# A change to a kernel

A Trainium2 kernel in raw Bass. Each change is traced through the code before it is run; then its result is given, and at the end why.

## The inputs

From the reference program:

~~~python
D_MODEL = 1024
BATCH = 1
SEQ = 512
DEPTH = 1
SB_HEADS = 16
SB_HEAD_DIM = 64
SB_WIDTH = SB_HEADS * SB_HEAD_DIM
RET_HEADS = 4
RET_QK_DIM = 256
RET_V_DIM = 2 * RET_QK_DIM
RET_QK_WIDTH = RET_HEADS * RET_QK_DIM
RET_V_WIDTH = RET_HEADS * RET_V_DIM
N_BRANCH = 2
BLOCK = 128
D_FF = -(-8 * D_MODEL // (3 * 256)) * 256
ROPE_BASE = 10000.0
EPS = 1e-6
N_MOD = 6
IN_SPLITS = (SB_WIDTH, 2 * SB_WIDTH, 3 * SB_WIDTH,
             3 * SB_WIDTH + RET_QK_WIDTH,
             3 * SB_WIDTH + 2 * RET_QK_WIDTH,
             3 * SB_WIDTH + 2 * RET_QK_WIDTH + RET_V_WIDTH,
             3 * SB_WIDTH + 2 * RET_QK_WIDTH + 2 * RET_V_WIDTH)
IN_WIDTH = 3 * SB_WIDTH + 2 * RET_QK_WIDTH + 2 * RET_V_WIDTH + N_BRANCH * D_MODEL
MEM_LEN = 256
MIX_WIDTH = D_MODEL
GDN_HEADS = 4
GDN_HEAD_DIM = 128
GDN_WIDTH = GDN_HEADS * GDN_HEAD_DIM
CFM_WIDTH = MIX_WIDTH - GDN_WIDTH
GDN_SHORT_CONV = 4
CHUNK = 64
CFM_KERNEL = 31
XATTN_HEADS = 4
D_FF_2 = 2816
FFN_CONV = 3
def setup_inputs(seed=0):
    out = dict(first_inputs(seed))
    for name, value in second_inputs(seed + 1).items():
        if name != "x":
            out[name + "_2"] = value
    return out
def setup_inputs(seed=0):
    import zlib
    import numpy as np
    out = dict(_drawn_inputs(seed))
    spreads = {}
    factors = {'g_norm1': 3.233,
     'b_branch': 8.0,
     'g_norm2': 3.221,
     'cfm_ln_b_2': 4.643,
     'ffn_conv_b_2': 3.966,
     'cfm_dw_b_2': 2.728}
    for name, (base, spread) in spreads.items():
        noise = np.random.default_rng([zlib.crc32(name.encode()), seed]).standard_normal(out[name].shape)
        drawn = base * np.exp(spread * noise) if base else spread * noise
        out[name] = jnp.asarray(drawn.astype(out[name].dtype))
    for name, factor in factors.items():
        out[name] = (out[name] * factor).astype(out[name].dtype)
    return out
~~~

## The kernel

This version passes the check below. Parts that the changes do not touch are left out, as marked.

~~~python
from contextlib import ExitStack, contextmanager
import numpy as np
import concourse.bass as bass
from concourse import mybir
F32 = mybir.dt.float32
F32R = mybir.dt.float32r
BF16 = mybir.dt.bfloat16
ALU = mybir.AluOpType
ACT = mybir.ActivationFunctionType
AX = mybir.AxisListType
P = 128
D = 1024
KT = D // P
T = 512
# ... lines 15 to 18 left out
AHEAD = RING - 1
# ... lines 20 to 24 left out
D_FF = 2816
FT = D_FF // P
# ... lines 27 to 32 left out
CONV_F = 3
# ... lines 34 to 44 left out
class At:
    def __init__(self, c, i=None, m=0):
        self.c, self.i, self.m = c, i, m
    def __add__(self, k):
        return At(self.c + k, self.i, self.m)
    def val(self):
        return self.c if self.i is None else self.i * self.m + self.c
    def slot(self, n):
        assert self.m % n == 0
        return self.c % n
    def div(self, n):
        assert self.m % n == 0
        return At(self.c // n, self.i, self.m // n)
# ... lines 58 to 60 left out
    def own(self, ins):
        ins.then_inc(self.sem, 1)
        self.at = self.at + 1
        self.eng.wait_ge(self.sem, self.at.val())
    def next(self, n=1):
        self.at = self.at + n
        self.eng.wait_ge(self.sem, self.at.val())
# ... lines 68 to 70 left out
def loop(eng, n, counts):
    start = [c.at.c for c, _ in counts]
    with eng.Fori(0, n) as i:
        for (c, per), s in zip(counts, start):
            c.at = At(s, i, per)
        yield i
        for (c, per), s in zip(counts, start):
            assert c.at.c == s + per, (str(c.sem), c.at.c - s, per)
    for (c, per), s in zip(counts, start):
        c.at = At(s + n * per)
PHASES = [
    ("sb_v", 8), ("sb_qk", 24), ("sb_out", 8), ("ret", 64), ("merge", 8), ("out", 8),
    ("ff_in", 44), ("ff_out", 24),
    ("gdn_in", 28), ("mix_out", 8), ("kv", 16), ("xq", 8), ("xo", 8), ("up", 44), ("down", 24),
# ... lines 85 to 91 stand in the diff
LEVELS = 7
COLS = [
    ("c", 8), ("b_ada", 48), ("g_norm1", 8), ("b_branch", 16), ("g_norm2", 8), ("g_final", 8),
    ("norm_g", 48), ("mem_g", 8), ("gdn_conv", 3 * GDN_H * CONV_G), ("cfm_conv", CFM_T * CONV_C), ("cfm_b", CFM_T),
    ("ln_g", CFM_T), ("ln_b", CFM_T), ("gdn_g", 1), ("a_log", 1), ("dt_bias", 1),
    ("ff_conv", 2 * FT * CONV_F), ("ff_conv_b", 2 * FT),
# ... lines 98 to 104 left out
U0, N_UNITS = starts(PHASES)
T0, _ = starts(TILES)
C0, N_COLS = starts(COLS)
# ... lines 108 to 129 left out
def build_program(nc, dram):
    ctx = ExitStack()
    with ctx:
# ... lines 133 to 148 left out
        x_hi = fixed("x_hi", (P, KT, T), F32R)
        x_lo = fixed("x_lo", (P, KT, T), F32R)
        cols = fixed("cols", (P, N_COLS))
# ... lines 152 to 171 left out
        tn = fixed("tn", (P, 2, T))
# ... lines 173 to 180 left out
        gate_t = tn
# ... lines 182 to 207 left out
        (ht, h_hi, h_lo), _ = overlay(
            over, ("ht", (P, 2, T), F32), ("h_hi", (P, FT, T), F32R), ("h_lo", (P, FT, T), F32R))
# ... lines 210 to 223 left out
        def product(m):
            return [sqacc[:], sqt[:], tn[:, 0, :], tn[:, 1, :], late[:, 0, :], late[:, 1, :], late[:, 2, :],
# ... lines 226 to 237 left out
        ht2 = sqt
        (g_hi, g_lo), _ = overlay(over, ("g_hi", (P, FT, T), F32R), ("g_lo", (P, FT, T), F32R))
        (yv2,), _ = overlay(x_at, ("yv2", (P, KT, T), F32))
        acc = ctx.enter_context(nc.psum_tensor("acc", [P, 2 * T], F32))
        aux = ctx.enter_context(nc.psum_tensor("aux", [P, 6 * T], F32))
        rs = aux[:, 5 * T:6 * T]
        def bank(t):
# ... lines 245 to 251 stand in the diff
        hi_ready, lo_ready, unit_used = sem("hi_ready"), sem("lo_ready"), sem("unit_used")
        acc_free = [sem("acc_free0"), sem("acc_free1")]
        S = {n: sem(n) for n in (
            "dve_step", "act_step", "pool_step",
            "decay_free", "decay_loaded", "consts_loaded", "x_loaded", "tables_loaded", "consts_ready", "stored",
            "ada0_loaded0", "ada0_loaded1", "ada0_loaded2", "ada0_loaded3", "ada1_loaded", "ada_used",
# ... lines 258 to 264 left out
            "resid_ready", "hidden_f", "hidden_hi", "hidden",
            "xg_ready", "xc_ready", "on_hi", "mem_loaded", "nega_ready", "ab_ready", "gb_ready", "gb_turned", "gbt_ready", "gc_done", "egc_ready", "gc_seen",
            "logits_ready", "scaled", "tap_made", "conv_ready", "kvq_ready", "gsq_ready", "gstat_done", "groot_ready", "k_normed", "q_normed",
            "cfin_ready", "gc_row", "egr_ready", "gc_masked", "dec_ready", "beta_row", "kb_ready",
            "kk_done", "xt_ready", "x_turned", "x_first", "kv_turned", "kv_token", "zz_done", "zs_ready",
            "xz_done", "x_upd", "x_new", "qk_done", "at_ready", "wt_done", "nwt_ready", "vnew_done", "vnew_ready", "o_done",
            "o_ready", "s_done", "s_ready", "qe_ready", "cf_pool", "cf_dve", "cfsum_done", "cfc_ready", "cfsq_ready",
# ... lines 272 to 278 stand in the diff
        block = ctx.enter_context(nc.Block())
        @block.sync
        def _(sp_):
            def load(u):
                s = u.slot(RING)
                if u.i is not None or u.c >= RING:
                    sp_.wait_ge(lo_ready, (u + (1 - RING)).val())
                if u.i is None:
                    src = dram["weights"][u.c]
                else:
                    src = dram["weights"][bass.ds(u.val(), 1), :, :].rearrange("a p n -> (a p) n")
                sp_.dma_start(raw[s][:], src).then_inc(raw_loaded[s], 16)
            sp_.dma_start(cols[:], dram["cols"]).then_inc(S["consts_loaded"], 16)
# ... lines 292 to 301 left out
            def load_units(first, end):
                with sp_.Fori(0, (end - first) // 4) as i:
# ... lines 304 to 309 left out
            with sp_.Fori(0, RET_H) as i:
                for j in range(16):
                    if 6 <= j < 14:
                        n = At(2 * KT + j - 6, i, 8)
                        sp_.wait_ge(S["ada_used"], n.val())
                        sp_.dma_start(ada1[:], dram["ada"][bass.ds(n.val(), 1), :, :]
                                      .rearrange("a p n -> (a p) n")).then_inc(S["ada1_loaded"], 16)
                    load(At(U0["ret"] + j, i, 16))
                    if j == 3:
                        sp_.wait_ge(S["decay_free"], i + 1)
                        sp_.dma_start(decay[:], dram["tables"][:, bass.ds(i * T + 2 * T, T)]
# ... lines 321 to 331 left out
        def _(pool):
            step = Count(pool, S["pool_step"])
            rsq, used = Count(pool, S["rsq_ready"]), Count(pool, S["rsq_used"])
            def add_square(k):
                rsq.next()
                if k:
                    used.own(nc.gpsimd.tensor_tensor(sqacc[:], sqacc[:], tn[:, k % 2, :], ALU.add))
                if k == KT - 1:
                    pool.sem_inc(S["sq_ready"], 1)
# ... lines 341 to 344 left out
            def split_lo(u):
                s = u.slot(RING)
                pool.wait_ge(hi_ready, (u + 1).val())
                nc.gpsimd.tensor_tensor(w_lo[s][:], raw[s][:], w_hi[s][:].bitcast(F32),
                                        ALU.subtract).then_inc(lo_ready, 1)
            def split_units(first, end):
                with pool.Fori(0, (end - first) // RING) as i:
# ... lines 352 to 372 left out
            pool.sem_inc(S["cf_pool"], 1)
# ... lines 374 to 381 left out
            split_units(U0["kv"] + RING, U0["up"])
            split_units(U0["up"], NU)
        @block.scalar
        def _(act):
# ... lines 386 to 389 left out
            def split_hi(u):
                if u.i is None and u.c >= NU:
                    return
                s = u.slot(RING)
                act.wait_ge(raw_loaded[s], (u.div(RING).val() + 1) * 16)
                if u.i is not None or u.c >= RING:
                    act.wait_ge(unit_used, (u + (1 - RING)).val())
                f(w_hi[s][:], raw[s][:]).then_inc(hi_ready, 1)
# ... lines 398 to 403 left out
            def norm_hi(shift):
                for k in range(KT):
                    own["normed"].next()
                    own["norm_hi"].own(f(x_hi[:, k, :], tn[:, k % 2, :], ACT.Identity,
                                         bias=mod[:, shift * KT + k:shift * KT + k + 1]))
            def square_tile(k):
                if k >= 3:
                    own["rsq_used"].next()
                own["rsq_ready"].own(f(tn[:, k % 2, :] if k else sqacc[:], resid[:, k, :], ACT.Square))
            def scaled_tile(k, gain):
                own["res_ready"].next()
                own["norm_hi"].own(f(x_hi[:, k, :], resid[:, k, :], scale=gain[:, k:k + 1]))
# ... lines 416 to 431 left out
            for half in range(2):
                for j in range(4):
                    split_hi(At(4 * half + j + AHEAD))
                act.wait_ge(unit_used, 4 * half + 4)
# ... lines 436 to 440 left out
            def qk_tile(u, t, dst, scale):
                split_hi(u + AHEAD)
                act.wait_ge(unit_used, (u + 1).val())
# ... lines 444 to 446 left out
            def pair(p):
# ... lines 448 to 478 left out
                act.wait_ge(unit_used, (u + 1).val())
                step.own(f(gates[:, p, :], bank(t), ACT.Identity, bias=cols[:, C0["b_branch"] + p:C0["b_branch"] + p + 1]))
                nc.scalar.sem_inc(acc_free[t.slot(2)], 1)
# ... lines 482 to 489 left out
            with loop(act, RET_H, [(own["rv_ready"], 4), (own["tile_done"], 8), (own["oraw_ready"], 4),
# ... lines 491 to 495 left out
                act.wait_ge(unit_used, (u0 + 8).val())
                for b in range(NB):
                    own["rv_ready"].own(f(rv[:, b, :], aux[:, (2 + b) * T:(3 + b) * T]))
                def gate(e):
                    split_hi(u0 + 8 + e + AHEAD)
                    act.wait_ge(unit_used, (u0 + 8 + e + 1).val())
                    own["gate_ready"].own(f(gate_t[:, e % 2, :], bank(At(e)), ACT.Silu))
                    nc.scalar.sem_inc(acc_free[e % 2], 1)
# ... lines 504 to 508 left out
                for e in range(RET_VT):
                    own["tile_done"].next()
                    own["oraw_ready"].own(f(oraw[:, e, :], bank(At(e))))
                    nc.scalar.sem_inc(acc_free[e % 2], 1)
# ... lines 513 to 522 left out
            with loop(act, 2, [(own["gate_ready"], 4), (own["merged_f"], 4), (own["merged_hi"], 4)]) as i:
                for n in range(4):
                    u = At(U0["merge"] + n, i, 4)
                    split_hi(u + AHEAD)
                    act.wait_ge(unit_used, (u + 1).val())
                    own["gate_ready"].own(f(gate_t[:, n % 2, :], bank(At(n)), ACT.Sigmoid,
                                            bias=cols[:, bass.ds(i * 4 + (C0["b_branch"] + KT + n), 1)]))
                    nc.scalar.sem_inc(acc_free[n % 2], 1)
# ... lines 531 to 538 left out
            with loop(act, FT // 2, [(own["gate_ready"], 2), (own["hidden_f"], 2), (own["hidden_hi"], 2)]) as i:
                for n in range(2):
                    u, t = At(U0["ff_in"] + 2 * n, i, 4), At(2 * n)
                    split_hi(u + AHEAD)
                    act.wait_ge(unit_used, (u + 1).val())
                    own["gate_ready"].own(f(gate_t[:, n, :], bank(t), ACT.Silu))
                    nc.scalar.sem_inc(acc_free[t.slot(2)], 1)
# ... lines 546 to 566 left out
            def free(t):
                nc.scalar.sem_inc(acc_free[t.slot(2)], 1)
# ... lines 569 to 645 left out
            for c in range(NB):
                own["x_turned"].next()
                act.wait_ge(unit_used, U0["gdn_in"] + 28)
# ... lines 649 to 678 left out
            def output_hi(c):
                own["on_ready"].next()
                own["on_hi"].own(f(chunk(x_hi, c), chunk(vf, c)))
# ... lines 682 to 699 left out
            roots(bank(At(T0["mix_out"] + 1)), 1.0 / (CFM_T * P), bank(At(T0["mix_out"] + 1)), own["rs_ready"])
# ... lines 701 to 703 left out
            for k in range(CFM_T):
                own["cfn_ready"].next()
                step.own(f(cfy[:, k, :], cfy[:, k, :], ACT.Silu, bias=cols[:, C0["ln_b"] + k:C0["ln_b"] + k + 1]))
                own["norm_hi"].own(f(x_hi[:, GDN_H + k, :], cfy[:, k, :]))
# ... lines 708 to 723 left out
            for n in range(KT):
                u, t = At(U0["kv"] + n), At(T0["kv"] + n)
                split_hi(u + AHEAD)
                act.wait_ge(unit_used, (u + 1).val())
                own["km_ready"].own(f(kmt[:, n, :], bank(t)[:, 0:MEM]))
                free(t)
                if n:
                    scaled_tile(n - 1, norm_g[2])
            for half in range(2):
# ... lines 733 to 738 left out
                act.wait_ge(unit_used, U0["kv"] + 12 + 4 * half)
# ... lines 740 to 749 left out
            def turned(h):
                own["px_turned"].next()
                own["pxt_ready"].own(f(pxt[:, h % 2, :], aux[:, 4 * T:6 * T]))
            def values_hi(h):
                for d in range(2):
                    own["tile_done"].next()
                    own["xo_hi_ready"].own(f(xo_hi[:, 2 * h + d, :], bank(At(T0["xq"] + V_AT[2 * h + d]))))
# ... lines 757 to 778 left out
            split_hi(At(U0["up"] + AHEAD))
            root(1.0 / D)
            for k in range(KT):
                own["res_ready"].next()
                own["norm_hi"].own(f(x_hi[:, k, :], resid[:, k, :], scale=norm_g[4][:, k:k + 1]))
                own["rsq_ready"].own(f(yv_o[:, k, :], resid[:, k, :], ACT.Square))
            split_hi(At(U0["up"] + 4))
            split_hi(At(U0["up"] + 5))
            root(1.0 / D)
            split_hi(At(U0["up"] + 6))
            split_hi(At(U0["up"] + 7))
            def first_tap(m, src, n):
                own["scaled"].next()
                w = cols[:, bass.ds(n * CONV_F + (C0["ff_conv"] + CONV_F - 1), 1)]
                b = cols[:, bass.ds(n + C0["ff_conv_b"], 1)]
                own["conv0_ready"].own(f(tn[:, m, :], src, ACT.Identity, scale=w, bias=b))
            def gate_half():
                own["conv2_ready"].next()
                own["silu2_ready"].own(f(tn[:, 0, :], tn[:, 0, :], ACT.Silu))
            def hidden_half(n):
                own["conv2_ready"].next()
                own["hidden_f"].next()
# ... lines 801 to 824 stand in the diff
            root(1.0 / D)
        @block.vector
        def _(dve):
            own = {n: Count(dve, S[n]) for n in S}
            step = own["dve_step"]
            V = nc.vector
            def col(name, k):
                return cols[:, bass.ds(k + C0[name], 1)]
            def free(t):
                V.sem_inc(acc_free[t.slot(2)], 1)
            def at_tile(buf, k):
                return buf[:, bass.ds(k, 1), :].rearrange("p a n -> p (a n)")
# ... lines 837 to 839 left out
            def evict(dst, t, end=None):
                (end or step).own(V.tensor_tensor(dst, bank(t), rs_sb, ALU.mult))
                free(t)
# ... lines 843 to 869 left out
            step.own(V.tensor_tensor(mod[:, 0:2 * KT], aux[:, 4 * T:4 * T + 2 * KT],
                                     cols[:, C0["b_ada"]:C0["b_ada"] + 2 * KT], ALU.add))
            step.own(V.scalar_tensor_tensor(gain1[:], mod[:, KT:2 * KT], 1.0,
                                            cols[:, C0["g_norm1"]:C0["g_norm1"] + KT], ALU.add, ALU.mult))
            def norm(gain, shift):
                own["rs_ready"].next()
                def low(k):
                    own["norm_hi"].next()
                    own["x_ready"].own(V.scalar_tensor_tensor(x_lo[:, k, :], tn[:, k % 2, :], shift[:, k:k + 1],
                                                              x_hi[:, k, :].bitcast(F32), ALU.add, ALU.subtract))
                for k in range(KT):
                    own["normed"].own(V.scalar_tensor_tensor(tn[:, k % 2, :], resid[:, k, :], gain[:, k:k + 1], rs,
# ... lines 882 to 887 left out
            def pair_values(p):
                own["vp_ready"].own(V.tensor_copy(vp, v_sb[:, :, bass.ds(p * P, P)]))
            def out_lo(t, p):
                own["osb_hi_ready"].next()
                own["osb_ready"].own(V.tensor_tensor(at_tile(osb_lo, p), bank(t), at_tile(osb_hi, p).bitcast(F32),
                                                     ALU.subtract))
                free(t)
            def qk_low(t, hi, lo, scale):
                own["qk_hi_ready"].next()
                own["qk_ready"].own(V.scalar_tensor_tensor(lo[:], bank(t), scale, hi[:].bitcast(F32), ALU.mult, ALU.subtract))
                free(t)
            def pair(p):
# ... lines 900 to 908 left out
                def low(h):
                    own["sp_hi_ready"].next()
                    own["sp_split"].own(V.tensor_tensor(sp_lo[h][:], sp[h][:], sp_hi[h][:].bitcast(F32), ALU.subtract))
# ... lines 912 to 931 left out
            for n in range(PAIRS):
                t = At(32 + n)
                own["gate_ready"].next()
                dve.wait_ge(unit_used, U0["sb_out"] + n + 1)
                own["msb_ready"].own(V.tensor_tensor(msb[:, n, :], bank(t), gates[:, n, :], ALU.mult))
                free(t)
# ... lines 938 to 943 left out
            def rotate(u, dst):
                a, b = bank(At(0)), bank(At(1))
                dve.wait_ge(unit_used, (u + 1).val())
                step.own(V.tensor_tensor(dst[:, 0, :], a, cos, ALU.mult))
                step.own(V.tensor_tensor(dst[:, 1, :], a, sin, ALU.mult))
                free(At(0))
                dve.wait_ge(unit_used, (u + 2).val())
                step.own(V.tensor_tensor(sqt[:], b, sin, ALU.mult))
                step.own(V.tensor_tensor(dst[:, 0, :], dst[:, 0, :], sqt[:], ALU.subtract))
                step.own(V.tensor_tensor(sqt[:], b, cos, ALU.mult))
                free(At(1))
                own["qk_rot"].own(V.tensor_tensor(dst[:, 1, :], dst[:, 1, :], sqt[:], ALU.add))
            def square(src, first, last):
                end = own["sq_ready"] if last else step
                if first:
                    end.own(V.tensor_tensor(sqacc[:], src, src, ALU.mult))
                else:
                    step.own(V.tensor_tensor(sqt[:], src, src, ALU.mult))
# ... lines 962 to 965 left out
            with loop(dve, RET_H, [(own["recip_ready"], 1), (own["rs_ready"], 1), (step, 10 + 3 + 6 + 1 + 1 + 16), (own["qk_rot"], 2), (own["ada_used"], 8), (own["ada1_loaded"], 16 * KT),
# ... lines 967 to 981 left out
                V.sem_inc(S["decay_free"], 1)
# ... lines 983 to 999 left out
                for n in range(KT):
                    if n % 2 == 0:
                        own["tile_done"].next()
                    else:
                        dve.wait_ge(unit_used, (u0 + 12 + n // 2 + 1).val())
# ... lines 1005 to 1025 left out
            with loop(dve, 2, [(step, 12)]) as i:
                for n in range(4):
                    dve.wait_ge(unit_used, At(U0["out"] + n + 1, i, 4).val())
                    residual(At(n), i * 4 + n, 2)
            V.sem_inc(S["sq_ready"], 1)
# ... lines 1031 to 1033 left out
            with loop(dve, FT // 2, [(own["gate_ready"], 2), (own["hidden_f"], 2), (own["hidden_hi"], 2),
                                     (own["hidden"], 2)]) as i:
                for n in range(2):
                    u, t = At(U0["ff_in"] + 2 * n + 1, i, 4), At(2 * n + 1)
                    own["gate_ready"].next()
                    dve.wait_ge(unit_used, (u + 1).val())
# ... lines 1040 to 1042 left out
                    own["hidden"].own(V.tensor_tensor(at_tile(h_lo, i * 2 + n), ht[:, n, :],
                                                      at_tile(h_hi, i * 2 + n).bitcast(F32), ALU.subtract))
# ... lines 1045 to 1049 left out
            for n in range(KT):
# ... lines 1051 to 1053 left out
                else:
                    dve.wait_ge(unit_used, U0["ff_out"] + 12 * (n // 4 + 1))
# ... lines 1056 to 1084 left out
            def next_residual(y, gain, x_gain):
# ... lines 1086 to 1106 left out
                V.sem_inc(S["sq_ready"], 1)
# ... lines 1108 to 1110 left out
            def up_residual():
# ... lines 1112 to 1130 left out
                V.sem_inc(S["sq_ready"], 1)
# ... lines 1132 to 1140 left out
            dve.wait_ge(unit_used, U0["gdn_in"] + 1)
# ... lines 1142 to 1156 left out
            def cfm_tile(n):
                t = t0 + CFM + 2 * n
                dve.wait_ge(unit_used, U0["gdn_in"] + CFM + 2 * n + 1)
# ... lines 1160 to 1172 left out
                dve.wait_ge(unit_used, U0["gdn_in"] + CFM + 2 * n + 2)
# ... lines 1174 to 1217 left out
            def conv_tile(k):
                t, y = t0 + KVQ + k, qkvf[:, k, :]
                dve.wait_ge(unit_used, U0["gdn_in"] + KVQ + k + 1)
                own["scaled"].own(V.tensor_tensor(bank(t), bank(t), rs_sb, ALU.mult))
# ... lines 1222 to 1256 left out
            def gate_tile(n):
                dve.wait_ge(unit_used, U0["gdn_in"] + GATE + n + 1 if n < GDN_H - 1 else U0["gdn_in"] + 28)
# ... lines 1259 to 1284 left out
            for n in range(n_solve):
# ... lines 1286 to 1295 left out
                else:
                    own["x_upd"].own(V.tensor_tensor(xt[c], xt[c], aux[:, (4 + b) * T:(5 + b) * T], ALU.subtract))
# ... lines 1298 to 1318 left out
            def output_low(c):
                own["on_hi"].next()
                own["xg_ready"].own(V.tensor_tensor(chunk(x_lo, c), chunk(vf, c), chunk(x_hi, c).bitcast(F32), ALU.subtract))
# ... lines 1322 to 1331 left out
            for k in range(CFM_T):
                own["cfc_ready"].own(V.scalar_tensor_tensor(cfy[:, k, :], bank(At(T0["mix_out"])), -1.0 / (CFM_T * P),
# ... lines 1334 to 1340 left out
            for k in range(CFM_T):
                own["cfn_ready"].own(V.scalar_tensor_tensor(cfy[:, k, :], cfy[:, k, :], param("ln_g", k),
                                                            bank(At(T0["mix_out"] + 1)), ALU.mult, ALU.mult))
                if k == 0:
                    gated_output(2)
            for k in range(CFM_T):
                own["norm_hi"].next()
                own["xc_ready"].own(V.tensor_tensor(x_lo[:, GDN_H + k, :], cfy[:, k, :], x_hi[:, GDN_H + k, :].bitcast(F32),
                                                    ALU.subtract))
# ... lines 1350 to 1353 left out
            def sublayer_tile(t, dst):
                step.own(V.tensor_copy(dst, bank(t)))
                free(t)
                step.own(V.tensor_tensor(sqt[:], dst, dst, ALU.mult))
                step.own(V.tensor_tensor(sqacc[:], sqacc[:], sqt[:], ALU.add))
            def end_squares():
                V.sem_inc(S["sq_ready"], 1)
# ... lines 1361 to 1365 left out
            for n in range(KT):
                dve.wait_ge(unit_used, U0["mix_out"] + n + 1)
# ... lines 1368 to 1371 left out
                else:
                    sublayer_tile(At(T0["mix_out"] + (n if n < 2 else n - 2)), yv[:, n, :])
# ... lines 1374 to 1379 left out
                elif n == 5:
                    own["mem_hi_ready"].next()
                    own["mem_ready"].own(V.tensor_tensor(mem_lo[:], memf[:], mem_hi[:].bitcast(F32), ALU.subtract))
# ... lines 1383 to 1385 left out
            def queries(n):
                dve.wait_ge(unit_used, U0["xq"] + n + 1)
                evict(qx[:, n, :], At(T0["xq"] + Q_AT[n]), own["qx_ready"])
# ... lines 1389 to 1401 left out
            def out_low(h):
                for d in range(2):
                    t, k = At(T0["xq"] + V_AT[2 * h + d]), 2 * h + d
                    own["xo_hi_ready"].next()
                    own["xo_ready"].own(V.tensor_tensor(xo_lo[:, k, :], bank(t), xo_hi[:, k, :].bitcast(F32), ALU.subtract))
                    free(t)
# ... lines 1408 to 1428 left out
            for n in range(KT):
                dve.wait_ge(unit_used, U0["xo"] + n + 1)
                if n < 4:
                    step.own(V.tensor_copy(yv_o[:, n, :], aux[:, n * T:(n + 1) * T]))
                    sublayer_sums(yv_o[:, n, :])
                else:
                    sublayer_tile(At(T0["xo"] + n - 4), yv_o[:, n, :])
# ... lines 1436 to 1470 stand in the diff
                    if n < 3:
                        own["tile_done"].next()
                    else:
                        dve.wait_ge(unit_used, At(U0["down"] + 12, i, 12).val())
                    sublayer_tile(At(T0["down"] + n, i, 4), at_tile(yv2, i * 4 + n))
            end_squares()
# ... lines 1477 to 1482 left out
        def _(pe):
# ... lines 1484 to 1487 left out
            def wait_bank(t):
                if t.i is not None or t.c >= 2:
                    pe.wait_ge(acc_free[t.slot(2)], t.div(2).val())
            def weights(u):
                pe.wait_ge(lo_ready, (u + 1).val())
                return w_hi[u.slot(RING)], w_lo[u.slot(RING)]
            def three(out, a_hi, a_lo, b_hi, b_lo, first, last):
                M(out, a_hi, b_hi, start=first, stop=False)
                M(out, a_hi, b_lo, start=False, stop=False)
                return M(out, a_lo, b_hi, start=False, stop=last)
            def wt(w, k):
                return w[:, k * P:(k + 1) * P]
            def pair_tiles(u, t, hi, lo, ready):
                wait_bank(t)
                wait_bank(t + 1)
                w = [weights(u), weights(u + 1)]
                for k in range(KT):
                    ready.next()
                    for j, (wh, wl) in enumerate(w):
                        m = three(bank(t + j), wt(wh, k), wt(wl, k), hi[:, k, :], lo[:, k, :], k == 0, k == KT - 1)
                        if k == KT - 1:
                            m.then_inc(unit_used, 1)
# ... lines 1510 to 1516 left out
            def tile(u, t, hi, lo, width=T, extra=0):
                wait_bank(t)
                wh, wl = weights(u)
                for k in range(KT):
                    if extra and k == KT - 1:
                        weights(u + extra)
                    m = three(bank(t)[:, 0:width], wt(wh, k), wt(wl, k), hi[:, k, :], lo[:, k, :], k == 0, k == KT - 1)
                m.then_inc(unit_used, 1 + extra)
            def token_tiles(u, banks, hi=x_hi, lo=x_lo, ready=None):
                for j in range(4):
                    wh, wl = weights(u + j)
                    for kk in range(2):
# ... lines 1529 to 1531 left out
                        for b, bk in enumerate(banks):
                            m = three(aux[:, bk * T:(bk + 1) * T],
                                      hi[:, k, b * P:(b + 1) * P], lo[:, k, b * P:(b + 1) * P],
                                      wh[:, kk * T:(kk + 1) * T], wl[:, kk * T:(kk + 1) * T], k == 0, k == KT - 1)
                    m.then_inc(unit_used, 1)
            def column_sums(at_, sources, blocks=NB):
                for k, src in enumerate(sources):
                    for b in range(blocks):
                        m = M(aux[:, at_ + b:at_ + b + 1], src[:, b * P:(b + 1) * P], ones[:, 0:1],
# ... lines 1541 to 1557 left out
            def modulation(src, m=0):
                for n in range(KT):
                    at_ = 4 * T + m * KT + n
                    ins = M(aux[:, at_:at_ + 1], src[:, n * P:(n + 1) * P], ones[:, 0:1], start=True, stop=True)
# ... lines 1562 to 1572 left out
            tile(At(8), At(0), x_hi, x_lo)
            tile(At(9), At(1), x_hi, x_lo)
# ... lines 1575 to 1607 left out
            def gate_half(u, t, first):
                if first:
                    wait_bank(t)
                wh, wl = weights(u)
                for k in range(0, KT // 2) if first else range(KT // 2, KT):
                    m = three(bank(t), wt(wh, k), wt(wl, k), x_hi[:, k, :], x_lo[:, k, :], k == 0, k == KT - 1)
                if not first:
                    m.then_inc(unit_used, 1)
# ... lines 1616 to 1645 left out
            with loop(pe, RET_H, [(own["qk_rot"], 2), (own["rv_ready"], 4), (own["rsc_ready"], 1), (own["sq_ready"], 1), (own["recip_ready"], 1),
# ... lines 1647 to 1676 left out
                def project(n, e):
                    wh, wl = weights(u0 + 12 + n // 2)
                    at_, t = (n % 2) * RET_VT + e, t0 + 12 + n
                    m = three(bank(t), wt(wh, at_), wt(wl, at_), orh[:, e, :], orl[:, e, :], e == 0, e == RET_VT - 1)
                    if e == RET_VT - 1:
                        m.then_inc(unit_used if n % 2 else S["tile_done"], 1)
# ... lines 1683 to 1702 left out
            def down(phase, t0, hi, lo):
# ... lines 1704 to 1706 left out
                with pe.Fori(0, 2) as i:
                    for n in range(4):
                        t = At(t0 + n, i, 4)
                        wait_bank(t)
                        for k in range(FT):
                            if n == 0 and k >= FT - 2:
                                pe.wait_ge(S["hidden"], (done + (k + 3 - FT)).val())
                            at_ = n * FT + k
                            u = At(U0[phase] + at_ // KT, i, 12)
                            if at_ % KT == 0 or k == 0:
                                wh, wl = weights(u)
                            m = three(bank(t), wt(wh, at_ % KT), wt(wl, at_ % KT), hi[:, k, :], lo[:, k, :],
                                      k == 0, k == FT - 1)
                            if at_ == 4 * FT - 1:
                                weights(u + 1)
                                m.then_inc(unit_used, 2)
                            elif at_ % KT == KT - 1:
                                m.then_inc(unit_used, 1)
# ... lines 1725 to 1739 left out
            wh, wl = weights(g0)
# ... lines 1741 to 1745 left out
            m.then_inc(unit_used, 1)
# ... lines 1747 to 1861 left out
            early = n_solve - NB
# ... lines 1863 to 1877 left out
            for n in range(n_solve):
                if n < 2:
                    own["x_first"].next()
                elif n >= NB:
                    pe.wait_ge(S["x_upd"], n - NB + 1 if n <= early + 2 else n - 2)
# ... lines 1883 to 1887 left out
                if n:
                    if n - 1 >= NB:
                        pe.wait_ge(S["x_new"], n - NB if n - 1 < early else min(n - 2, early))
# ... lines 1891 to 1962 left out
            mix_w = [weights(mix_u + n) for n in range(4)]
            def gated(n, first, end, last):
                out, (wh, wl) = mix_banks[n][:, first:end], mix_w[n]
                for k in range(GDN_H):
                    M(out, wt(wh, k), x_hi[:, k, first:end], start=n != 1 and first == 0 and k == 0, stop=False,
                      skip_group_check=True)
                    M(out, wt(wh, k), x_lo[:, k, first:end], start=False, stop=False, skip_group_check=True)
                    m = M(out, wt(wl, k), x_hi[:, k, first:end], start=False, stop=last and k == GDN_H - 1,
                          skip_group_check=True)
                return m
            def channels(n, k):
                out, (wh, wl) = mix_banks[n], mix_w[n]
                M(out, wt(wh, k), x_hi[:, k, :], start=n == 1 and k == GDN_H, stop=False, skip_group_check=True)
                M(out, wt(wh, k), x_lo[:, k, :], start=False, stop=False, skip_group_check=True)
                M(out, wt(wl, k), x_hi[:, k, :], start=False, stop=False, skip_group_check=True)
# ... lines 1978 to 1993 left out
            for n in range(4):
                gated(n, 0 if n == 1 else half, T, True).then_inc(unit_used, 1)
                if n == 0:
                    memory_sums()
            for n in range(4, 8):
                tile(mix_u + n, mix_t + (n - 2), x_hi, x_lo)
            stat()
            own["mem_ready"].next()
            for n in range(KT):
                tile(At(U0["kv"] + n), At(T0["kv"] + n), mem_hi, mem_lo, width=MEM)
# ... lines 2004 to 2010 left out
            def queries(n):
                tile(At(U0["xq"] + n), At(T0["xq"] + Q_AT[n]), x_hi, x_lo)
# ... lines 2013 to 2022 left out
            def turn_probabilities(h):
                own["pxn_ready"].next()
                if h:
                    pe.wait_ge(S["pxt_ready"], h)
# ... lines 2027 to 2031 left out
            def value(h):
                own["pxt_ready"].next()
                for d in range(2):
                    t, k = At(T0["xq"] + V_AT[2 * h + d]), 2 * h + d
# ... lines 2036 to 2040 left out
            def project(n, first, end):
                wh, wl = weights(At(U0["xo"] + n))
                for k in range(first, end):
                    m = three(aux[:, n * T:(n + 1) * T], wt(wh, k), wt(wl, k), xo_hi[:, k, :], xo_lo[:, k, :],
                              k == 0, k == KT - 1)
                if end == KT:
                    m.then_inc(unit_used, 1)
# ... lines 2048 to 2065 left out
            own["xo_ready"].next(4)
# ... lines 2067 to 2073 left out
            own["xo_ready"].next(2)
            project(0, 4, 6)
            project(1, 4, 6)
            own["xo_ready"].next(2)
# ... lines 2078 to 2081 left out
            for n in range(4, KT):
                tile(At(U0["xo"] + n), At(T0["xo"] + n - 4), xo_hi, xo_lo)
            stat_spread()
            def up_part(n, first, end):
                wh, wl = weights(At(U0["up"] + n))
                for k in range(first, end):
                    m = three(up_bank(n), wt(wh, k), wt(wl, k), x_hi[:, k, :], x_lo[:, k, :], k == 0, k == KT - 1)
                if end == KT:
                    m.then_inc(unit_used, 1)
            wait_bank(At(T0["up"]))
            wait_bank(At(T0["up"] + 1))
            for k in range(KT):
                own["x_ready"].next()
                for n in range(4):
                    up_part(n, k, k + 1)
            stat()
            up_part(4, 0, KT // 2)
# ... lines 2099 to 2109 stand in the diff
    k, n = w.shape
    return w.reshape(k // P, P, n // P, P).transpose(2, 1, 0, 3).reshape(n // P, P, k)
def token_units(w):
    k, n = w.shape
    return w.reshape(k // (2 * P), 2, P, n // T, T).transpose(3, 0, 2, 1, 4).reshape(-1, P, UNIT)
def zeros(n):
    return np.zeros((n, P, UNIT), np.float32)
# ... lines 2117 to 2121 left out
def down_units(w):
    f = w.reshape(FT, P, KT, P).transpose(2, 0, 1, 3).reshape(2, 4 * FT // KT, KT, P, P).transpose(0, 1, 3, 2, 4)
    f = f.reshape(2, 4 * FT // KT, P, UNIT)
# ... lines 2125 to 2139 left out
def halves_in_turn(v):
    return np.moveaxis(v.reshape(v.shape[:-1] + (2, FT, P)), -3, -2).reshape(v.shape)
def columns(v):
    return v.reshape(-1, P).T
def weight_stream(i):
# ... lines 2145 to 2156 left out
    return {
# ... lines 2158 to 2170 left out
        "up": interleave(feature_units(i["ffn_w_up_2"][0][:, :D_FF]), feature_units(i["ffn_w_up_2"][0][:, D_FF:])),
        "down": down_units(i["ffn_w_down_2"][0]),
    }
def parameter_columns(i):
    return {
# ... lines 2176 to 2183 left out
        "ff_conv": tap_columns(halves_in_turn(i["ffn_conv_w_2"][0])),
        "ff_conv_b": columns(halves_in_turn(i["ffn_conv_b_2"][0])),
    }
def laid_out(i):
# ... lines 2188 to 2193 left out
    arrays = {
        "weights": np.concatenate([stream[n] for n, _ in PHASES]), "ada": ada,
        "cols": np.concatenate([params[n] for n, _ in COLS], 1), "small": small, "tables": tables, "x": x,
# ... lines 2197 to 2199 left out
def kernel(**inputs):
# ... lines 2201 to 2204 left out
    dram = {n: nc.dram_tensor(f"in_{n}", a.shape, mybir.dt.from_np(a.dtype), kind="ExternalInput").ap()
            for n, a in arrays.items()}
    dram["out"] = nc.dram_tensor("out", (P, KT, T), F32, kind="ExternalOutput").ap()
# ... lines 2208 to 2211 left out
~~~

## The check

Each version is built for the chip and then run in the instruction-level simulator with its race detector on. The run must end, and the outputs must be finite and agree with the reference within bounds. A version can fail by a data race, a semaphore race, a deadlock, NaN or inf, wrong values, a read of memory that it has not written, or a refusal by the build. The simulator fills memory that was never written with NaN and refuses most reads of bytes that still belong to an earlier tile.

## Change 1, to the kernel above

~~~diff
--- before.py
+++ after.py
@@ -85,7 +85,7 @@
 ]
 TILES = [
     ("first", 188), ("gdn_in", 25), ("mix_out", 6), ("kv", 8), ("xq", 8), ("x_val", 8), ("xo", 4),
-    ("up", 40), ("down", 8),
+    ("up", 22), ("down", 8),
 ]
 AB, CFM, KVQ, GATE = 0, 1, 9, 21
 Q_AT, V_AT = (0, 1, 2, 3, 4, 5, 8, 9), (6, 7, 10, 11, 12, 13, 14, 15)
@@ -245,7 +245,8 @@
             b = t.slot(2)
             return acc[:, b * T:(b + 1) * T]
         def up_bank(n):
-            return aux[:, (n - 2) * T:(n - 1) * T] if 2 <= n < 6 else bank(At(T0["up"] + (n if n < 2 else n - 4)))
+            j = n if n < 6 else (n - 6) % 4
+            return aux[:, (j - 2) * T:(j - 1) * T] if j >= 2 else acc[:, j * T:(j + 1) * T]
         def sem(name):
             return ctx.enter_context(nc.semaphore(name))
         raw_loaded = [sem(f"raw_loaded{s}") for s in range(RING)]
@@ -272,7 +273,7 @@
             "cfn_ready", "osq_ready", "ostat_done", "on_ready",
             "memsq_ready", "memstat_done", "memroot_ready", "memn_ready", "mem_hi_ready", "mem_ready",
             "km_ready", "vm_ready", "qx_ready", "xs_done", "xmax_ready", "px_ready", "pxn_ready", "px_turned",
-            "pxt_ready", "xo_hi_ready", "xo_ready", "conv0_ready", "conv2_ready", "silu2_ready",
+            "pxt_ready", "xo_hi_ready", "xo_ready", "conv0_ready", "up_free", "conv2_ready", "silu2_ready",
         )}
         NU = N_UNITS
         SC = SB_DIM ** -0.5
@@ -801,24 +802,24 @@
                 own["hidden_hi"].own(f(at_tile(g_hi, n), ht2[:]))
             def at_tile(buf, k):
                 return buf[:, bass.ds(k, 1), :].rearrange("p a n -> p (a n)")
+            early = {1: (8, 9), 2: (10, None), 3: (11, None)}
             for n in range(4):
-                if 2 * n + AHEAD >= 8:
-                    split_hi(At(U0["up"] + 2 * n + AHEAD))
+                a, b = early.get(n, (None, None))
+                if a:
+                    split_hi(At(U0["up"] + a))
                 first_tap(0, up_bank(2 * n), 2 * n)
+                if b:
+                    split_hi(At(U0["up"] + b))
+                first_tap(1, up_bank(2 * n + 1), 2 * n + 1)
                 gate_half()
-                if 2 * n + 1 + AHEAD >= 8:
-                    split_hi(At(U0["up"] + 2 * n + 1 + AHEAD))
-                first_tap(1, up_bank(2 * n + 1), 2 * n + 1)
                 hidden_half(n)
             with loop(act, FT // 2 - 2, [(own["scaled"], 4), (own["conv0_ready"], 4), (own["conv2_ready"], 4),
                                          (own["silu2_ready"], 2), (own["hidden_f"], 2), (own["hidden_hi"], 2)]) as i:
-                u, t = At(U0["up"] + 8, i, 4), At(T0["up"] + 4, i, 4)
                 for n in range(2):
-                    split_hi(u + 2 * n + AHEAD)
-                    first_tap(0, bank(t + 2 * n), i * 4 + (8 + 2 * n))
+                    for m in range(2):
+                        split_hi(At(U0["up"] + 12 + 2 * n + m, i, 4))
+                        first_tap(m, up_bank(8 + 2 * n + m), i * 4 + (8 + 2 * n + m))
                     gate_half()
-                    split_hi(u + 2 * n + 1 + AHEAD)
-                    first_tap(1, bank(t + 2 * n + 1), i * 4 + (9 + 2 * n))
                     hidden_half(i * 2 + (4 + n))
             for u in range(U0["down"], U0["down"] + 24):
                 split_hi(At(u + AHEAD))
@@ -1436,35 +1437,46 @@
             end_squares()
             invert()
             up_residual()
-            def up_taps(m, src, u, n):
+            def up_scaled(n, u):
                 dve.wait_ge(unit_used, (u + 1).val())
+                src = up_bank(n)
                 own["scaled"].own(V.tensor_tensor(src, src, rs_sb, ALU.mult))
+            def up_taps(n, c):
+                m, src = n % 2, up_bank(n)
                 own["conv0_ready"].next()
                 for d in range(1, CONV_F):
-                    w, y = cols[:, bass.ds(n * CONV_F + (C0["ff_conv"] + CONV_F - 1 - d), 1)], tn[:, m, d:]
+                    w, y = cols[:, bass.ds(c * CONV_F + (C0["ff_conv"] + CONV_F - 1 - d), 1)], tn[:, m, d:]
                     ins = V.scalar_tensor_tensor(y, src[:, 0:T - d], w, y, ALU.mult, ALU.add)
                     (step if d < CONV_F - 1 else own["conv2_ready"]).own(ins)
-            def up_hidden(n):
+                j = n if n < 6 else (n - 6) % 4
+                if j < 2:
+                    V.sem_inc(acc_free[j], 1)
+                elif j < 4:
+                    V.sem_inc(S["up_free"], 1)
+            def up_block(n, u, c, ahead=True):
+                up_scaled(2 * n + 1, u + 1)
+                up_taps(2 * n, c)
+                up_taps(2 * n + 1, c + 1)
                 own["silu2_ready"].next()
                 own["hidden_f"].own(V.tensor_tensor(ht2[:], tn[:, 0, :], tn[:, 1, :], ALU.mult))
+                if ahead:
+                    up_scaled(2 * n + 2, u + 2)
+            def up_low(k):
                 own["hidden_hi"].next()
-                own["hidden"].own(V.tensor_tensor(at_tile(g_lo, n), ht2[:], at_tile(g_hi, n).bitcast(F32), ALU.subtract))
+                own["hidden"].own(V.tensor_tensor(at_tile(g_lo, k), ht2[:], at_tile(g_hi, k).bitcast(F32), ALU.subtract))
+            up_scaled(0, At(U0["up"]))
             for n in range(4):
-                for m in range(2):
-                    u = 2 * n + m
-                    up_taps(m, up_bank(u), At(U0["up"] + u), u)
-                    if u < 2 or u >= 6:
-                        free(At(T0["up"] + (u if u < 2 else u - 4)))
-                up_hidden(n)
-            with loop(dve, FT // 2 - 2, [(step, 4), (own["scaled"], 4), (own["conv0_ready"], 4), (own["conv2_ready"], 4),
+                up_block(n, At(U0["up"] + 2 * n), 2 * n)
+                up_low(n)
+            with loop(dve, FT // 2 - 3, [(step, 4), (own["scaled"], 4), (own["conv0_ready"], 4), (own["conv2_ready"], 4),
                                          (own["silu2_ready"], 2), (own["hidden_f"], 2), (own["hidden_hi"], 2),
                                          (own["hidden"], 2)]) as i:
                 for n in range(2):
-                    for m in range(2):
-                        t = At(T0["up"] + 4 + 2 * n + m, i, 4)
-                        up_taps(m, bank(t), At(U0["up"] + 8 + 2 * n + m, i, 4), i * 4 + (8 + 2 * n + m))
-                        free(t)
-                    up_hidden(i * 2 + (4 + n))
+                    up_block(4 + n, At(U0["up"] + 8 + 2 * n, i, 4), i * 4 + (8 + 2 * n))
+                    up_low(i * 2 + (4 + n))
+            for n in range(FT - 2, FT):
+                up_block(n, At(U0["up"] + 2 * n), 2 * n, ahead=n < FT - 1)
+                up_low(n)
             step.own(V.memset(sqacc[:], 0.0))
             with loop(dve, 2, [(step, 12), (own["tile_done"], 3)]) as i:
                 for n in range(4):
@@ -2099,11 +2111,21 @@
             spread_rs()
             up_part(4, KT // 2, KT)
             up_part(5, 0, KT)
-            tile(At(U0["up"] + 6), At(T0["up"] + 2), x_hi, x_lo)
-            tile(At(U0["up"] + 7), At(T0["up"] + 3), x_hi, x_lo)
-            with pe.Fori(0, FT // 2 - 2) as i:
-                for k in range(4):
-                    tile(At(U0["up"] + 8 + k, i, 4), At(T0["up"] + 4 + k, i, 4), x_hi, x_lo)
+            def up_tile(n, u):
+                wh, wl = weights(u)
+                for k in range(KT):
+                    m = three(up_bank(n), wt(wh, k), wt(wl, k), x_hi[:, k, :], x_lo[:, k, :], k == 0, k == KT - 1)
+                m.then_inc(unit_used, 1)
+            for n in (6, 7):
+                wait_bank(At(T0["up"] + n - 4))
+                up_tile(n, At(U0["up"] + n))
+            with loop(pe, FT // 2 - 2, [(own["up_free"], 2)]) as i:
+                for n in range(8, 12):
+                    if n < 10:
+                        own["up_free"].next()
+                    else:
+                        wait_bank(At(T0["up"] + n - 6, i, 2))
+                    up_tile(n, At(U0["up"] + n, i, 4))
             down("down", T0["down"], g_hi, g_lo)
             stat_spread()
 def feature_units(w):
~~~

### Trace

1. Hunks in order.
- `TILES`: "up" goes from 40 to 22, so `T0["down"]` moves.
- `up_bank(n)`: tiles 0 and 1 use acc halves 0 and 1, tiles 2 to 5 use aux banks 0 to 3. From 6 on, period 4: acc 0, acc 1, aux 0, aux 1.
- New semaphore `up_free`.
- ScalarE: both `first_tap` calls come before `gate_half`. Weight splits are reordered through `early` and a loop that starts at up unit 12. The `down` split loop is only context.
- VectorE: `up_scaled`, `up_taps`, `up_block` and `up_low` run one tile ahead. The loop is cut to FT // 2 - 3, with the last two blocks unrolled.
- TensorE: `up_tile`, with waits on `acc_free` and `up_free`.

2. Does the tile count match? FT = 2816 / 128 = 22, so there are 44 up tiles. Those in acc are 0, 1, 6, 7, 10, 11, ..., 42, 43, which is 2 + 20 = 22. The count agrees with the constant.

3. Does bank parity agree? The sums 188+25+6+8+8+8+4 put `T0["up"]` at 247, if `starts` is cumulative. `At(247).slot(2)` is 1, yet `up_bank(0)` is now acc half 0. The waits and the halves are therefore crossed.
- Both initial `wait_bank` calls precede any `up_part`, so tiles 0 and 1 are covered.
- VectorE frees by `acc_free[j]`, with j the physical half. Tile 0 brings `acc_free[0]` to 125 and tile 1 brings `acc_free[1]` to 124.
- Tile 6 waits on At(249), which is `acc_free[1]` >= 124, tile 1's release. It writes half 0, which VectorE released earlier in its own order. Tile 7 waits on `acc_free[0]` >= 125 and writes half 1, already covered by tile 6's wait.
- In the loop, tile 10 + 4i waits for `acc_free[1]` >= 125 + i (tile 7 when i = 0), and tile 11 + 4i for `acc_free[0]` >= 126 + i. Each pair again covers both halves.
The crossing is only a stricter wait.

4. Does `down` start correctly? `T0["down"]` becomes 269, odd as 287 was. Tile 269 waits for `acc_free[1]` >= 134, which is 123 + 11 releases, the last by tile 43. Tile 270 waits for `acc_free[0]` >= 135 = 124 + 11. Closed.

5. `up_free`: VectorE increments it for tiles 2, 3, 8, 9, ..., 40, 41, which is 20 times. TensorE waits twice in each of 9 trips. Tile 8 waits for 1 (tile 2, aux 0) and tile 9 for 2 (tile 3, aux 1). With i = 1, tile 12 waits for 3 (tile 8, aux 0). With i = 8, tile 40 waits for 17 (tile 36) and tile 41 for 18. Banks and counts agree.

6. tn and PSUM between ScalarE and VectorE. `first_tap(1, ...)` now runs while VectorE taps tile 2n, but on the other bank and the other tn half. `up_taps` waits for `conv0_ready` before it touches its own bank. `up_scaled(2n+2)` follows the product of tn halves, whose `own` waits for completion, so the next `first_tap(0)` cannot overwrite tn early. The PSUM page of the Trainium skill makes same-bank, same-quadrant access by two engines an error; no pair here meets in one bank. Closed.

7. VectorE loop counts: per trip there are 4 step, 4 scaled, 4 conv0, 4 conv2, 2 silu2, 2 hidden_f, 2 hidden_hi and 2 hidden. Eight trips cover blocks 4 to 19, then 20 and 21 follow. The last passes `ahead=False`, so there are 44 `up_scaled` calls against 44 `first_tap` waits. Closed.

8. Does each weight unit get exactly one `split_hi`? Count from `U0["up"]`. Before the blocks the code splits AHEAD, then 4, 5, 6, 7, so AHEAD is 3 and RING is 4. That also agrees with `u.slot(RING)` under a multiplier of 4.
- Before the change: 8, 9 and 10 in the first four blocks, then the loop's 9 x 4 units, 11 to 46. The down loop `split_hi(At(u + AHEAD))` begins at 44 + 3 = 47. No gap, no repeat.
- After: `early` gives 8, 9, 10, 11. The loop `split_hi(At(U0["up"] + 12 + 2 * n + m, i, 4))` covers 12 to 15 at i = 0, 28 to 31 at i = 4, and 44 to 47 at i = 8.
- The down loop still begins at 47. Unit 47, which is `U0["down"] + 3`, is split twice.

9. Is the second split ordered harmlessly? `split_hi` waits for `raw_loaded[s]` and for `unit_used` >= u + 1 - RING, meaning up tile 43 is done. Both waits were already met by the first split, so they do not hold the second. It reads `raw[s]` and rewrites `w_hi[s]`.
- GpSimd's `split_lo` for 47 reads `w_hi[s]` and `raw[s]` once `hi_ready` counts unit 47. Between the two splits ScalarE waits for `scaled`, `conv2_ready` and `hidden_f`, all from VectorE. VectorE depends on TensorE up tiles, which use `lo_ready` only through unit 43. Nothing orders GpSimd's read of unit 47 before ScalarE's second write.
- After `lo_ready` counts 47, the sync engine may load unit 51 into the same `raw[s]` while ScalarE reads it a second time. No wait holds that DMA for the second split.
- TensorE reads `w_hi[s]` for down unit 47 after `lo_ready`, also unordered with the second write.

10. The count fails too. The second split increments `hi_ready` once more. `split_lo` waits for `hi_ready` >= u + 1, so the wait for unit 48 is met by the repeat of 47. GpSimd may then read slot 48's `w_hi` while ScalarE is still to write it, and the same holds for later units. All these increments come from ScalarE in order, so this is a shifted count that exposes memory, more than a race of rival increments.

11. Could a hang come first? Split 12 + 4i waits for tile 8 + 4i, whose weights are split earlier; tile 10 needs tile 7's release, which block 3 gives before it needs tile 8. Split 47 waits for tile 43, which uses unit 43, split in trip 7. An excess `hi_ready` only lets waits pass early. No cycle appears.

12. Weighing: tile, bank and tap bookkeeping closes. The fault that holds on every schedule is the repeated split of unit 47, an unordered ScalarE write of `w_hi[s]` against GpSimd's read and TensorE's, with a raw reload behind it. The shifted `hi_ready` count adds more unordered reads, and wrong down-projection weights would be its numerical form. A race detector should meet the unordered access first, so the forecast is a data race.

Verdict before the run: it fails with a data race (chance of passing: 4 in 100).

### Result

The version failed with a data race.

~~~text
RaceCondition: Single-core race (core 0)
READ(raw3_52) without proper synchronization with prior op WRITE(raw3_52) that updates raw_loaded3 to 1232, but this READ only waited on raw_loaded3 >= 1216. The prior op is SDMA packets on HWDGE queue of SP (qSPDynamicHW) engines 0,1,2,3,4,5,6,7,8,9,10,11,12,13,14,15 (#365 on engine 0).
Prior Instruction I-568 :  SP DMACopy out=[dt.float32@raw3_52_set:[[1024, 128], [1, 1024]], R64[SP_bcreg0_lo:SP_bcreg0_hi]] in=[dt.float32@in_weights_set:R[SP_tmp_566][[1024, 128], [1, 1024]], R64[SP_bcreg0_lo:SP_bcreg0_hi]] queue=qSPDynamicHW mode=Copy oob_is_err=True cce_op=AluOpType.bypass single_packet=False ant_dge_precooked=True  update:S[raw_loaded3]+=16
Current Instruction I-3399 : ACT Activation wait:S[unit_used]>=300 out=[dt.float32r@w_hi3_56_set:[[1024, 128], [1, 1024]]] in=[dt.float32@raw3_52_set:[[1024, 128], [1, 1024]], 0, 1, 0] func=ActivationFunctionType.Copy  update:S[hi_ready]++1
~~~

## Trying a fix

Steps 8 and 9 found it: I-3399 is the repeated split of up unit 47, absolute 303, hence `unit_used` >= 300 and `raw_loaded3` >= 1216; I-568 reloads unit 307, to 1232. Starting the down loop one unit later removes the duplicate and keeps the new order.

~~~diff
--- before.py
+++ after.py
@@ -822,5 +822,5 @@
                     gate_half()
                     hidden_half(i * 2 + (4 + n))
-            for u in range(U0["down"], U0["down"] + 24):
+            for u in range(U0["down"] + 1, U0["down"] + 24):
                 split_hi(At(u + AHEAD))
             root(1.0 / D)
~~~

Splits now run 12 to 47 in the loop and 48 to 67 after it, so each unit is split once and `hi_ready` again equals the unit count. Split 48 waits for `unit_used` >= 301, which down unit 300 supplies from weights already split, so no cycle opens. The remaining risk is a second fault in the unprinted lines that the early stop hid; bank, tap and release counts agree where printed. Chance of passing: 90 in 100.

The patched version passed the check.

The run confirms that the seam was the fault met and that no second fault lay behind it in the check; it was not run on a chip. The patch cures the fault and adds no wait. It gives up nothing of the change: the new split order and banks stay. Ending the ScalarE loop's splits at unit 46 would also mend it, with the last trip taken apart. No run tested the bank or `up_free` hunks alone.

## Why change 1 failed

The rule is the message's: a read and a DMA write of the same bytes need an order between them, in one direction or the other. `load` puts the reload after the split by waiting on `lo_ready`, which counts one `split_lo` per unit and so covers one `split_hi`, not a repeat.

Before the change the up loop ended at unit 46 from `U0["up"]`, and the down loop's 47 was the first split of that unit.

A chip is exposed too: here no semaphore orders the reload against ScalarE's second read, and unsynced access is a real hazard (the Trainium skill, Architecture).

The trace in hindsight. Steps 8 and 9 decided it, and they hold: the repeated unit and the reload behind it are the pair that the message names. Step 12 put "`w_hi[s]` against GpSimd's read and TensorE's" foremost, with the reload second; the reload was reported.

Step 8 inferred AHEAD 3 and RING 4 with the definition of RING left out; the waits in the message agree with both.

The `hi_ready` shift of step 10 follows from the same repeat, and the patched version lacks it. That version keeps every bank, `up_free` and tap line, so the doubts of steps 3 to 7 and 11 close for the check only.

To carry over. When a loop that prefetches ahead is re-based, list the units that each loop issues and check the seam with the next, unchanged loop: a unit issued twice finds its waits already met and adds one to the counts that later stages wait for.
